# A change to a kernel

A Trainium2 kernel in raw Bass. Each change is traced through the code before it is run; then its result is given, and at the end why.

## The inputs

From the reference program:

~~~python
D_MODEL = 1024
BATCH = 1
SEQ = 512
DEPTH = 1
HEAD_DIM = 64
N_FOX_HEADS = 8
N_SB_HEADS = 8
FOX_WIDTH = N_FOX_HEADS * HEAD_DIM
SB_WIDTH = N_SB_HEADS * HEAD_DIM
N_GROUPS = 4
EXPERTS_PER_GROUP = 4
N_EXPERTS = N_GROUPS * EXPERTS_PER_GROUP
TOP_K_EXPERTS = 2
D_FF_EXPERT = D_MODEL // 2
Q_BLOCK = 128
RMS_EPS = 1e-6
N_MOD = 6
IN_SPLITS = (
    FOX_WIDTH, 2 * FOX_WIDTH, 3 * FOX_WIDTH,
    3 * FOX_WIDTH + N_FOX_HEADS,
    3 * FOX_WIDTH + N_FOX_HEADS + SB_WIDTH,
    3 * FOX_WIDTH + N_FOX_HEADS + 2 * SB_WIDTH,
    3 * FOX_WIDTH + N_FOX_HEADS + 3 * SB_WIDTH,
    3 * FOX_WIDTH + N_FOX_HEADS + 3 * SB_WIDTH + D_MODEL,
)
N_IN = 3 * FOX_WIDTH + N_FOX_HEADS + 3 * SB_WIDTH + 2 * D_MODEL
DEPTH_2 = 2
N_A_LAYERS = (DEPTH_2 + 1) // 2
N_C_LAYERS = DEPTH_2 // 2
D_FF = 4 * D_MODEL
EPS = 1e-6
NEG = -1e30
CONV_WIDTH = D_MODEL // 2
CONV_GROUPS = 8
CONV_K = 3
MLA_HEADS = 8
MLA_NOPE = 64
MLA_ROPE = 32
MLA_V = 64
MLA_KV_RANK = 256
ROPE_THETA = 10000.0
def setup_inputs(seed=0):
    out = dict(first_inputs(seed))
    for name, value in second_inputs(seed + 1).items():
        if name != "x":
            out[name + "_2"] = value
    return out
def setup_inputs(seed=0):
    import zlib
    import numpy as np
    out = dict(_drawn_inputs(seed))
    spreads = {}
    factors = {'norm1_g': 5.952,
     'b_forget': 6.237,
     'norm2_g': 3.916,
     'router_group_b': 7.004,
     'router_expert_b': 8.0,
     'a_q_norm_2': 8.0,
     'a_kv_norm_2': 5.044,
     'c_cmp_pe_k_2': 8.0}
    for name, (base, spread) in spreads.items():
        noise = np.random.default_rng([zlib.crc32(name.encode()), seed]).standard_normal(out[name].shape)
        drawn = base * np.exp(spread * noise) if base else spread * noise
        out[name] = jnp.asarray(drawn.astype(out[name].dtype))
    for name, factor in factors.items():
        out[name] = (out[name] * factor).astype(out[name].dtype)
    return out
~~~

## The kernel

This version passes the check below. Parts that the changes do not touch are left out, as marked.

~~~python
import numpy as np
import concourse.bass as bass
from concourse import mybir
F32 = mybir.dt.float32
F32R = mybir.dt.float32r
BF16 = mybir.dt.bfloat16
I32 = mybir.dt.int32
ALU = mybir.AluOpType
ACT = mybir.ActivationFunctionType
AX = mybir.AxisListType
P = 128
D = 1024
T = 512
NT = T // P
ND = D // P
# ... lines 16 to 27 left out
MLA_H, NOPE, ROPE_D = 8, 64, 32
QK_D = NOPE + ROPE_D
# ... lines 30 to 33 left out
FF = 4 * D
# ... lines 35 to 38 left out
for _name, _rows in VECS:
    VEC_AT[_name] = _n
# ... lines 41 to 43 left out
CH = {}
_n = 0
for _name, _rows in [("mod", 24), ("qkv", 12), ("gates", 12), ("wout", 4), ("moe", 96), ("ain", 10),
                     ("qup", 3), ("kvup", 1), ("aout", 4), ("up0", 16), ("down0", 16), ("cin", 10),
                     ("cout", 4), ("up1", 16), ("down1", 16)]:
    CH[_name] = _n
    _n += _rows
GR = {}
_n = 2
for _name, _rows in [("mod", 12), ("qkv", 6), ("gates", 8), ("wout", 2), ("ain", 6),
                     ("qup", 2), ("kvup", 2), ("aout", 2), ("up0", 8), ("down0", 2), ("cin", 6),
                     ("cout", 2), ("up1", 8), ("down1", 2)]:
    GR[_name] = _n
    _n += _rows
GU_AT = [0, 4, 10, 16]
DN_AT = [8, 14, 20, 22]
# ... lines 60 to 67 stand in the diff
AHEAD = 16
def constants():
    f = np.float32
    p = np.arange(P)[:, None]
    j = np.arange(T)[None, :] - (T - P)
    ident = np.eye(P, dtype=f)
    caus = np.where(j <= p, 0.0, MASKED).astype(f)
    dist = np.where(j <= p, p - j, FAR).astype(f)
    strict = np.where(np.arange(P)[None, :] < p, 0.0, MASKED).astype(f)
    tok = np.arange(T).reshape(NT, P).T.astype(f)
    starts = np.arange(NCMP) * CMP_STRIDE
    centre = (starts + (CMP_LEN - 1) / 2.0).astype(f)
# ... lines 80 to 99 left out
def program(nc, a, out, stop=99):
# ... lines 101 to 104 left out
    X = sb("X", [P, NT, D])
    ht_at = nc.sbuf_base
    HT = sb("HT", [P, ND, T])
    HTH = nc.alloc_sbuf_tensor_at("HTH", [P, ND, T], F32R, offset=ht_at)
    HTL = sb("HTL", [P, ND, T], F32R)
# ... lines 110 to 113 left out
    NAT = sb("NAT", [P, NT, D])
# ... lines 115 to 119 left out
    SW = sb("SW", [P, ND, SW_N])
    ROW = sb("ROW", [P, D])
    COLS = sb("COLS", [P, NVEC])
    MCOLS = sb("MCOLS", [P, 48])
    GS = sb("GS", [P, 2, ND])
# ... lines 125 to 139 left out
    mod_dram = nc.dram_tensor("mod_scratch", (1, 6 * D), F32).ap()
    disp = nc.dram_tensor("dispatch_rows", (ROWS + P, D), F32).ap()
    back = nc.dram_tensor("expert_rows", (ROWS, D), F32).ap()
# ... lines 143 to 156 left out
    def part_no(stage, part, turn=0, per_turn=0):
        return SPLIT[stage] + part + turn * per_turn
# ... lines 159 to 187 left out
    o_tp, o_ht = sem("O_transposed"), sem("OT_written")
# ... lines 189 to 191 left out
    x_tp, x_ht, gu_done, silu_done, act_done, a_tp, a_ht, down_done, y_ev = (
        sem(f"moe_{x}") for x in ("rows_transposed", "rows_T", "gate_up", "silu", "act",
                                  "act_transposed", "act_T", "down", "y_copied"))
# ... lines 195 to 205 left out
    ADAB, MODR = BIG[0:1, 0:6 * D], BIG[0:1, 6 * D:12 * D]
    VROWS, MROWS = BIG[0:NVEC, 12 * D:12 * D + P], BIG[0:48, 12 * D + P:12 * D + 2 * P]
    TMPB = BIG[:, 12 * D + 2 * P:12 * D + 3 * P]
# ... lines 209 to 211 left out
    OT, MT, SIG = big(0, ND, T), big(4096, ND, T), big(8192, 8, T)
    GBS = NAT[:, :, T:D]
# ... lines 214 to 222 left out
    YG = big(0, 8, D)
    ZERO = BIG[:, 15360:16384]
    FINAL_ROW = BIG[:, 8192:8192 + D]
    GBT, GCT, HVT, CQ, CKV = big(0, 4, T), big(2048, 4, T), big(4096, 4, T), big(6144, 6, T), big(9216, 2, T)
    YC, QM, KN, KM = GBT, big(2048, MLA_H, T), big(6144, NT, MLA_H, QK_D), big(12288, MLA_H, T)
    KRN, KR2, RT = big(10240, NT, 32), big(10368, NT, 32), big(10496, 3, 512)
    OT2, SQ = big(6144, 4, T), NAT
# ... lines 230 to 233 left out
    KGH, KGL = HTH, HTL
    MN = NAT
    CONV = big(12288, 4, T)
    Q2, KG, VG = big(0, ND, T), [big(4096, 4, T), big(6144, 4, T)], [big(8192, NT, 256), big(9216, NT, 256)]
# ... lines 238 to 241 left out
    H1 = big(0, FF // P, T)
# ... lines 243 to 276 left out
    with block as blk:
        @blk.sync
        def _(sp):
# ... lines 280 to 298 left out
            for g, c0 in enumerate([0, 512, 1024, 1544, 2056, 2568]):
                halves(CH["qkv"] + 2 * g, w_in, c0)
            if stop < 3:
                return
            for half in range(2):
                n = CH["gates"] + 6 * half
# ... lines 305 to 308 left out
            for half in range(2):
                halves(CH["wout"] + 2 * half, a["w_out"][0], half * W)
            if stop < 4:
                return
            with sp.Fori(0, EXPERTS // 4) as i:
                for e in range(4):
# ... lines 315 to 317 left out
                    for m in range(4):
                        w = a["expert_w_gate"] if m < 2 else a["expert_w_up"]
                        load(CH["moe"] + GU_AT[e] + m, expert(w, e, KK * (m % 2), 0), turn=i, per_turn=24)
                    for d in DOWN_AFTER[e]:
                        for half in range(2):
                            load(CH["moe"] + DN_AT[d] + half, expert(a["expert_w_down"], d, 0, half * W),
# ... lines 324 to 338 left out
            for g in range(5):
                halves(CH["ain"] + 2 * g, aw, g * W)
            qup = a["a_w_q_up_2"][0]
            load(CH["qup"], tall(qup, 0, 0))
            load(CH["qup"] + 1, tall(qup, 4, 0, 2), 2)
            load(CH["qup"] + 2, tall(qup, 0, W, 6, 256), 6, 256)
            load(CH["kvup"], tall(a["a_w_kv_up_2"][0], 0, 0, 2, 1024), 2, 1024)
            for half in range(2):
                halves(CH["aout"] + 2 * half, a["a_w_out_2"][0], half * W)
            def mlp(layer):
                w1, w2 = a["mlp_w1_2"][layer], a["mlp_w2_2"][layer]
                with sp.Fori(0, 2) as i:
                    for g in range(4):
                        for h in range(2):
                            load(CH[f"up{layer}"] + 2 * g + h,
                                 w1[h * KK * P:(h + 1) * KK * P, bass.ds(i * (4 * W) + g * W, W)]
                                 .rearrange("(t p) n -> p t n", p=P), turn=i, per_turn=8)
                with sp.Fori(0, 2) as i:
                    for m in range(8):
                        load(CH[f"down{layer}"] + m, w2[m * KK * P:(m + 1) * KK * P, bass.ds(i * W, W)]
# ... lines 359 to 363 left out
            for g in range(5):
                halves(CH["cin"] + 2 * g, cw, g * W)
            for half in range(2):
                halves(CH["cout"] + 2 * half, a["c_w_out_2"][0], half * W)
# ... lines 368 to 373 left out
        NORM_LOW = {name: ND * (n + 1) for n, name in enumerate(["qkv", "ain", "up0", "cin", "up1"])}
# ... lines 375 to 401 left out
        def move_probs(eng, copy, kind, n0, it, U, u, i, b):
# ... lines 403 to 405 left out
            rows = m[0][1]
            src = PB[4 + u % 2][0:rows, 0:len(m) * P]
            copy(PT[0:rows, u % 2, 0:len(m), :], src.rearrange("p (a b) -> p a b", b=P)).then_inc(ev[u % 2], 1)
        def splitter(split, stage, chunks, turn=0, parts_a_turn=0, chunks_a_turn=0):
            done = [0]
            def upto(n):
                while done[0] < min(n, 2 * len(chunks)):
                    q = done[0]
                    split(stage, q, chunks[q // 2], turn, parts_a_turn, chunks_a_turn)
                    done[0] += 1
            return upto
        def chunk_list(stage, count):
            return [CH[stage] + m for m in range(count)]
# ... lines 419 to 426 stand in the diff
            def link(ins):
                ins.then_inc(act_chain, 1)
                chain[0] += 1
                act.wait_ge(act_chain, chain[0])
            def first(dst, src):
                act.dma_start(dst, src).then_inc(loaded, 16)
            def rest(dst, src):
                act.dma_start(dst, src).then_inc(loaded_rest, 16)
            def later(dst, src):
                act.dma_start(dst, src).then_inc(aux_in, 16)
            def gain_row(src):
# ... lines 438 to 440 left out
            for name, rows in VECS:
# ... lines 442 to 444 left out
                first(VROWS[VEC_AT[name]:VEC_AT[name] + rows, :], src.rearrange("a (r p) -> (a r) p", p=P))
# ... lines 446 to 456 left out
            rest(BIG[:, 12 * D + 3 * P:12 * D + 4 * P], a["k_caus"][:, T - P:T])
            rest(COS[:, :, :], a["k_cos"].rearrange("p (a b) -> p a b", a=NT))
            rest(SIN[:, :, :], a["k_sin"].rearrange("p (a b) -> p a b", a=NT))
            for s in range(2):
                act.wait_ge(acc_free[s], GR["qkv"] // 2)
# ... lines 462 to 465 left out
            gain_row(row_on_all(mod_dram[0, 2 * D:3 * D]))
# ... lines 467 to 481 left out
            def affine(gain, shift, split=True):
                for d in range(0, ND, 2):
                    act.wait_ge(n_tp, tps[0] + d + 1)
                    bias = shift[:, d:d + 1] if shift is not None else 0.0
                    if split:
                        nc.scalar.activation(EXACT[d], PB[d][:, :], ACT.Identity, bias=bias, scale=gain[:, d:d + 1])
                        nc.scalar.activation(HTH[:, d, :], PB[d][:, :], ACT.Identity, bias=bias,
                                             scale=gain[:, d:d + 1]).then_inc(norm_high[0], 1)
                        continue
                    nc.scalar.activation(HT[:, d, :], PB[d][:, :], ACT.Identity, bias=bias,
                                         scale=gain[:, d:d + 1]).then_inc(n_ht, 1)
                tps[0] += ND
            def split(stage, q, n, turn, parts_a_turn, chunks_a_turn):
                act.wait_ge(arrived[n % SLOTS], slot_count(n, turn, chunks_a_turn))
# ... lines 496 to 503 stand in the diff
                for b in range(banks):
                    ins = nc.scalar.activation(dst(b), PB[b][:, 0:width], func, scale=scale)
                ins.then_inc(acc_free[0], 1)
            def pair_highs(kind, it, p):
                u0, U = ATT[kind][0], len(units(kind))
                used = AHEAD + u0 + it * U - U + 8 * (p + 1)
                wait_apart(act, qk, used)
                q, k = (QA, KA) if kind == "fox" else (QB, KB)
                for m, src in enumerate((q, k)):
                    at_ = bass.ds(it * 2 + p, 1)
                    ins = nc.scalar.copy(PAIR_H[p][:, m, :], src[:, at_, :].rearrange("p a b -> p (a b)"))
                ins.then_inc(pair_high, 1)
                if kind == "fox":
                    wait_apart(act, scored, used)
                    nc.scalar.copy(GBS[:, 2 * p:2 * p + 2, :], GB[:, bass.ds(it * 4 + 2 * p, 2), :]).then_inc(sums_in, 1)
            def attention(kind):
# ... lines 520 to 522 left out
                with act.Fori(0, turns) as it:
                    n0 = AHEAD + u0 + it * U
                    for s in range(U + lag):
# ... lines 526 to 541 left out
                        if s >= lag:
                            u, h, i, b = us[s - lag]
                            if evac_by_scalar(u, i):
                                move_probs(act, nc.scalar.copy, kind, n0, it, U, u, i, b)
            def heads_T(base, dst, count):
                for d in range(0, count, 2):
                    act.wait_ge(o_tp, base + d + 1)
                    nc.scalar.copy(dst[:, d, :], PB[d][:, :]).then_inc(o_ht, 1)
# ... lines 550 to 552 left out
            g = GR["qkv"]
            upto = splitter(split, "qkv", chunk_list("qkv", 12))
# ... lines 555 to 568 left out
            for h in range(0, NH1, 2):
                act.wait_ge(fg_mm, h + 2)
                nc.scalar.copy(GB[:, h, :], PB[h][:, :])
# ... lines 572 to 576 left out
            meet(act, "act")
            heads_T(0, OT, ND)
            if stop < 3:
                return
            meet(act, "act")
            g = GR["gates"]
            upto = splitter(split, "gates", GATE_CHUNKS)
            for half in range(2):
                for m in range(2):
                    upto(8 * half + 4 * m + 5)
                    act.wait_ge(acc_free[1], (g + 4 * half) // 2)
                    if half:
# ... lines 589 to 594 stand in the diff
            later(FIRSTK, a["k_first"])
            later(BASE, a["k_base"])
            later(TRI, a["k_tri"])
            later(SPK, a["k_spare"])
            gain_row(row_on_all(mod_dram[0, 5 * D:6 * D]))
            stats(X)
            affine(GS[:, 1, :], MCOLS[:, 24:32], split=False)
            act.wait_ge(r_exp_in, 1)
            nc.scalar.activation(RG[:, 1], RG[:, 0], ACT.Exp)
            nc.scalar.activation(RG[:, 9, :, 0:1], RG[:, 8, :, 0:1], ACT.Exp).then_inc(r_exp, 1)
            meet(act, "act")
# ... lines 606 to 616 left out
            def result(E, e, before):
                act.wait_ge(down_done, E + 1)
                act.wait_ge(y_out[e % 2], (before + 1) * 16)
                nc.scalar.copy(YN[e % 2][:, 0:W], PB[5][:, :])
                nc.scalar.copy(YN[e % 2][:, W:D], PB[6][:, :]).then_inc(y_ev, 1)
            expert(0, 0)
            with act.Fori(0, EXPERTS // 4) as it:
                for e in range(4):
                    E = it * 4 + e
# ... lines 626 to 630 left out
            with act.Fori(0, SPARE) as t:
                with act.If(t < n_spare):
                    E = t + EXPERTS
# ... lines 634 to 643 left out
            g = GR["ain"]
            upto = splitter(split, "ain", chunk_list("ain", 10))
# ... lines 646 to 659 left out
            evac(GR["kvup"], lambda b: KVN[:, b, 0:W])
            act.wait_ge(acc_done, GR["kvup"] + 2)
            later(CAUS, a["k_caus"])
            gain_row(row_on_all(a["norm_mix_post_2"][0]))
            for h in range(0, MLA_H, 2):
                act.wait_ge(m_tp, h + 1)
                nc.scalar.mul(QM[0:QK_D, h, :], PB[h][0:QK_D, :], QK_D ** -0.5).then_inc(m_ht, 1)
            for h in range(0, MLA_H, 2):
                act.wait_ge(m_tp, MLA_H + h + 1)
                nc.scalar.copy(KM[0:QK_D, h, :], PB[h][0:QK_D, :]).then_inc(m_ht, 1)
            meet(act, "act")
# ... lines 671 to 677 stand in the diff
                stats(X, fresh=True)
                gain_row(row_on_all(a["norm_mlp_post_2"][layer]))
                v = VEC_AT["norm_mlp_pre_2"] + 8 * layer
                affine(COLS[:, v:v + 8], None)
                g = GR[f"up{layer}"]
                with act.Fori(0, 2) as it:
                    upto = splitter(split, f"up{layer}", chunk_list(f"up{layer}", 8), it, 16, 8)
                    for m in (0, 2):
                        upto(4 * m + 6)
                        wait_apart(act, acc_done, g + m + 1 + it * 4)
                        for b in range(4):
                            dst = H1[:, bass.ds(it * 16 + 4 * m + b, 1), :].rearrange("p a b -> p (a b)")
# ... lines 690 to 692 left out
                        dst = H1[:, bass.ds(it * 16 + 4 * m, 4), :]
# ... lines 694 to 696 left out
                upto = splitter(split, f"down{layer}", chunk_list(f"down{layer}", 16))
                upto(18)
                evac(GR[f"down{layer}"], lambda b: MN[:, b, 0:W])
                upto(32)
                projection_in(GR[f"down{layer}"])
# ... lines 702 to 715 left out
            g = GR["cin"]
            upto = splitter(split, "cin", chunk_list("cin", 10))
            upto(6)
            act.wait_ge(norm_low, NORM_LOW["cin"])
# ... lines 720 to 727 left out
            for j in range(2):
                nc.scalar.copy(KG[1][0:DH, 2 * j, :], PB[j][0:DH, :])
                nc.scalar.copy(KG[1][DH:P, 2 * j + 1, :], PB[j][DH:P, :])
                ins = nc.scalar.copy(VG[1][:, 2 * j:2 * j + 2, :], PB[2 + j][:, :].rearrange("p (a b) -> p a b", a=2))
# ... lines 732 to 740 left out
            for g in range(NSA_G):
                for m in range(2):
                    nc.scalar.copy(KGH[:, 2 * g + m, :], KG[m][:, g, :]).then_inc(kg_high, 1)
# ... lines 744 to 746 left out
                    act.wait_ge(c_mm, 2 + 2 * m + par + 1)
                    nc.scalar.activation(HD[:, m, 2 * par:2 * par + 2, :].rearrange("p a b -> p (a b)"),
                                         PB[2 * m + par][0:DH, 0:2 * NCMP], ACT.Gelu_apprx_tanh,
                                         bias=BC[:, m:m + 1]).then_inc(c_act, 1)
            act.wait_ge(c_dve, 4)
            act.dma_start(KC[DH:P, :, :], KC[0:DH, :, :]).then_inc(c_dup, 16)
            act.wait_ge(c_dup, 80)
            nc.scalar.copy(KCH[:, :, :], KC[:, :, :]).then_inc(kg_high, 1)
            meet(act, "act")
            later(DIST, a["k_dist"])
            meet(act, "act")
# ... lines 758 to 764 stand in the diff
            chain = [0]
            def link(ins):
                ins.then_inc(pool_chain, 1)
                chain[0] += 1
                pool.wait_ge(pool_chain, chain[0])
            nc.gpsimd.memset(ZERO, 0.0).then_inc(zeroed, 1)
            meet(pool, "pool")
            highs = [0]
            def low_parts():
                for d in range(ND):
                    pool.wait_ge(norm_high[d % 2], highs[0] + d // 2 + 1)
                    nc.gpsimd.tensor_tensor(HTL[:, d, :], EXACT[d], HTH[:, d, :].bitcast(F32), ALU.subtract).then_inc(norm_low, 1)
                highs[0] += ND // 2
# ... lines 778 to 801 left out
            def pair_lows(kind, before, q, k):
                with pool.Fori(0, ATT[kind][1]) as it:
                    for p in range(2):
                        wait_apart(pool, pair_high, before + it * 2 + p + 1)
                        for m, src in enumerate((q, k)):
                            ins = nc.gpsimd.tensor_tensor(PAIR_L[p][:, m, :], one(src, it * 2 + p),
                                                          PAIR_H[p][:, m, :].bitcast(F32), ALU.subtract)
# ... lines 809 to 836 left out
            with pool.Fori(0, EXPERTS // 4) as it:
                for e in range(4):
                    E = it * 4 + e
# ... lines 840 to 845 left out
            with pool.Fori(0, SPARE) as t:
                with pool.If(t < n_spare):
                    E = t + EXPERTS
# ... lines 849 to 860 left out
            g = GR["ain"]
# ... lines 862 to 884 left out
            for g in range(NSA_G):
                for m in range(2):
                    pool.wait_ge(kg_high, 2 * g + m + 1)
                    n = 2 * g + m
                    nc.gpsimd.tensor_tensor(KGL[:, n, :], KG[m][:, g, :], KGH[:, n, :].bitcast(F32), ALU.subtract)
            pool.wait_ge(kg_high, 9)
            nc.gpsimd.tensor_tensor(KCL[:, :, :], KC[:, :, :], KCH[:, :, :].bitcast(F32), ALU.subtract)
# ... lines 892 to 895 left out
            with pool.Fori(0, turns) as it:
                nc.gpsimd.tensor_copy(SLS[:, :], SLOPE[:, bass.ds(it * NSA_R, NSA_R)]).then_inc(sls_ready, 1)
                wait_apart(pool, sls_ready, it + 1)
                for r in range(NSA_R):
# ... lines 900 to 905 left out
                    nc.gpsimd.tensor_tensor(QST[r][other, :], q[own, :], QST[r][own, :].bitcast(F32), ALU.subtract).then_inc(q_ready, 1)
# ... lines 907 to 917 left out
        def _(pe):
# ... lines 919 to 924 left out
            def group(g, c, kind, src, chunks=2, turn=0, groups_a_turn=0, chunks_a_turn=0, k_base=0,
                      k_total=None, opens=True, closes=True):
                if opens:
                    await_set(g, turn, groups_a_turn)
                for m in range(chunks):
                    await_chunk(c + m, turn, chunks_a_turn)
                    w = slot(c + m)
                    for b in range(4):
                        for k in range(KK):
                            kk = k_base + m * KK + k
                            if kind == "T":
                                lhs, rhs = w[:, k, b * P:(b + 1) * P], src[:, kk, :]
                            else:
                                lhs, rhs = src[:, kk, b * P:(b + 1) * P], w[:, k, :]
                            ins = pe.matmul(PB[4 * (g % 2) + b][:, :], lhs, rhs,
                                            start=(opens and m == 0 and k == 0),
                                            stop=(closes and m == chunks - 1 and k == KK - 1))
                            if b == 0 and k == 0:
                                begin(ins, c + m)
                if closes:
                    ins.then_inc(acc_done, 1)
# ... lines 946 to 952 left out
            def split_group(g, stage, q0, kind, parts=4, turn=0, groups_a_turn=0, parts_a_turn=0, wait_norm=None):
                await_set(g, turn, groups_a_turn)
                for m in range(parts):
                    q = q0 + m
                    pe.wait_ge(low_ready, part_no(stage, q, turn, parts_a_turn) + 1)
                    w = (WH[:, q % 2], WL[:, q % 2])
                    for b in range(4):
                        for k in range(2):
                            kk = 2 * (q % 2) + k if kind == "D" else 2 * m + k
                            if wait_norm is not None and (b == 0 or m == 0 and k == 0):
                                pe.wait_ge(norm_low, wait_norm - ND + max(kk, b) + 1)
                            for n, ins in enumerate(three(PB[4 * (g % 2) + b][:, :], w, k, (HTH, HTL), kk, kind,
                                                          slice(b * P, (b + 1) * P), m == 0 and k == 0,
                                                          m == parts - 1 and k == 1)):
                                if b == 0 and k == 0 and n == 0:
                                    ins.then_inc(part_begun, 1)
                                if b == 0 and k == 0 and n == 1 and q % 2 == 0:
                                    begin(ins, None)
                ins.then_inc(acc_done, 1)
# ... lines 972 to 994 left out
            rows = [0]
            def rows_to_T():
                for d in range(ND):
                    for i in range(NT):
                        if d == 0:
                            pe.wait_ge(n_xn, rows[0] * NT + i + 1)
                        ins = pe.transpose(PB[d][:, i * P:(i + 1) * P], NAT[:, i, d * P:(d + 1) * P], IDENT[:, :])
                    ins.then_inc(n_tp, 1)
                rows[0] += 1
# ... lines 1004 to 1050 left out
            for m, kind in enumerate("TTNTTN"):
                split_group(GR["qkv"] + m, "qkv", 4 * m, kind, wait_norm=NORM_LOW["qkv"] if m == 0 else None)
# ... lines 1053 to 1055 left out
            for k in range(ND):
                for n, x in enumerate((HTH, HTL)):
                    ins = pe.matmul(PB[0][0:NH1, :], SW[:, k, SW_FA:SW_FA + NH1], x[:, k, :].bitcast(F32),
                                    start=(k == 0 and n == 0), stop=(k == ND - 1 and n == 1))
# ... lines 1060 to 1075 left out
            meet(pe, "pe")
            heads_T(ND)
            pe.wait_ge(o_ht, ND)
            if stop < 3:
                return
            meet(pe, "pe")
            for half in range(2):
                c, g = CH["gates"] + 6 * half, GR["gates"] + 4 * half
                split_group(g, "gates", 8 * half, "T")
                group(g + 1, c + 2, "T", OT, chunks=1)
                split_group(g + 2, "gates", 8 * half + 4, "T")
# ... lines 1087 to 1093 stand in the diff
            for i in range(NT):
                for k in range(ND):
                    ins = pe.matmul(PB[0][:, i * 32:i * 32 + 20], HT[:, k, i * P:(i + 1) * P], SW[:, k, SW_RG:SW_N],
                                    start=(k == 0), stop=(k == ND - 1))
            ins.then_inc(r_mm, 1)
            pe.wait_ge(r_oh, 1)
            for i in range(NT):
                for m in range(i + 1):
                    pe.matmul(PB[1][:, i * EXPERTS:(i + 1) * EXPERTS], TRI if m == i else ONES[:, 0:P], OH[:, 2, m, :],
                              start=(m == 0), stop=(m == i))
            for i in range(NT):
                ins = pe.matmul(PB[2][:, 0:EXPERTS], ONES[:, 0:P], OH[:, 2, i, :], start=(i == 0), stop=(i == NT - 1))
# ... lines 1106 to 1109 left out
            def rows_T(E, e, before):
                pe.wait_ge(xs_in[e % 2], (before + 1) * 16)
                for d in range(ND):
# ... lines 1113 to 1130 left out
            def down(E, e, weights, starts):
# ... lines 1132 to 1141 left out
            with pe.Fori(0, EXPERTS // 4) as it:
                def ring(at):
                    def chunk(m):
                        await_chunk(CH["moe"] + at + m, it, 24)
                        return slot(CH["moe"] + at + m)
                    return chunk
                for e in range(4):
                    gate_up(it * 4 + e, e, ring(GU_AT[e]), True)
                    for n, d in enumerate(DOWN_AFTER[e]):
# ... lines 1151 to 1153 left out
                        down(it * 4 + d, d, ring(DN_AT[d]), True)
# ... lines 1155 to 1157 left out
            with pe.Fori(0, SPARE) as t:
                with pe.If(t < n_spare):
                    E = t + EXPERTS
# ... lines 1161 to 1164 left out
                    down(E, 0, lambda m: SPW[:, 4 + m], False)
# ... lines 1166 to 1169 left out
            for m in range(5):
                split_group(GR["ain"] + m, "ain", 4 * m, "T", wait_norm=NORM_LOW["ain"] if m == 0 else None)
            g = GR["ain"] + 5
            await_set(g)
            for i in range(NT):
                for k in range(ND):
                    for n, x in enumerate((HTH, HTL)):
                        ins = pe.matmul(PB[4][:, i * 32:(i + 1) * 32], x[:, k, i * P:(i + 1) * P].bitcast(F32),
                                        SW[:, k, SW_KR:SW_KR + 32], start=(k == 0 and n == 0), stop=(k == ND - 1 and n == 1))
# ... lines 1179 to 1189 left out
            g, c = GR["qup"], CH["qup"]
# ... lines 1191 to 1211 left out
            g, c = GR["kvup"], CH["kvup"]
# ... lines 1213 to 1229 left out
                        pe.wait_ge(m_ht, MLA_H)
                    for i in range(NT):
                        src = QN[:, i, h * QK_D:(h + 1) * QK_D] if m == 0 else KN[:, i, h, :]
                        ins = pe.transpose(PB[h][0:QK_D, i * P:(i + 1) * P], src, IDENT[:, :])
                    ins.then_inc(m_tp, 1)
            meet(pe, "pe")
            attention("mla", lambda it, h, i, b, nk: [(QS[0:QK_D, h, i * P:(i + 1) * P],
                                                       KM[0:QK_D, bass.ds(it * 2 + h, 1), 0:nk].rearrange("p a b -> p (a b)"))],
                      lambda it, h, b, j, n: KVN[:, j, bass.ds((it * 2 + h) * P + NOPE, DH)],
                      lambda it, h: pe.wait_ge(heads_in, it + NH1 + 1) if h == 0 else None)
            meet(pe, "pe")
# ... lines 1241 to 1249 stand in the diff
                with pe.Fori(0, 2) as it:
                    for m in range(4):
                        split_group(GR[f"up{layer}"] + m, f"up{layer}", 4 * m, "T", turn=it, groups_a_turn=4, parts_a_turn=16)
                meet(pe, "pe")
                for half in range(2):
                    split_group(GR[f"down{layer}"] + half, f"down{layer}", 16 * half, "D", parts=16)
            mlp(0)
            if stop < 7:
                return
            rows_to_T()
            g = GR["cin"]
            for m in range(3):
                split_group(g + m, "cin", 4 * m, "T", wait_norm=NORM_LOW["cin"] if m == 0 else None)
            for m in range(3, 5):
                await_set(g + m)
                bank = 4 * ((g + m) % 2)
                for n in range(4):
                    q = 4 * m + n
                    pe.wait_ge(low_ready, part_no("cin", q) + 1)
                    w = (WH[:, q % 2], WL[:, q % 2])
                    wv = tuple(t[:, :, 256:512] for t in w)
                    for b in range(2 + NT):
                        for k in range(2):
                            kk, ends = 2 * n + k, (n == 0 and k == 0, n == 3 and k == 1)
                            if b < 2:
                                mms = three(PB[bank + b][:, :], w, k, (HTH, HTL), kk, "T", slice(b * P, (b + 1) * P), *ends)
                            else:
                                i = b - 2
                                ends = (ends[0] and i % 2 == 0, ends[1] and i % 2 == 1)
                                mms = three(PB[bank + 2 + i // 2][:, (i % 2) * 256:(i % 2) * 256 + 256], wv, k, (HTH, HTL),
                                            kk, "N", slice(i * P, (i + 1) * P), *ends)
# ... lines 1281 to 1288 left out
            for i in range(NT):
                for k in range(ND):
                    for n, x in enumerate((HTH, HTL)):
                        ins = pe.matmul(PB[bank][:, i * 48:(i + 1) * 48], x[:, k, i * P:(i + 1) * P].bitcast(F32),
                                        SW[:, k, SW_GT:SW_GT + 48], start=(k == 0 and n == 0), stop=(k == ND - 1 and n == 1))
# ... lines 1294 to 1322 left out
                q = QST[h][:, i * P:(i + 1) * P]
                if b == 0:
                    return [(q, one_of(keys_, it, NCMP + 1)) for keys_ in (KCH, KCL)]
                return [(q, one_of(keys_, it * 2 + b - 1, nk)) for keys_ in (KGH, KGL)]
            def one_of(v, n, width):
                return v[:, bass.ds(n, 1), 0:width].rearrange("p a b -> p (a b)")
            def nsa_v(it, h, b, j, n):
                if b == 0:
                    return VCS[:, 0, :]
                return VG[b - 1][:, j, bass.ds(it * DH, DH)]
            attention("nsa", nsa_products, nsa_v, lambda it, h: pe.wait_ge(q_ready, it * NSA_R + h + 1))
            meet(pe, "pe")
# ... lines 1335 to 1341 stand in the diff
            chain = [0]
            def link(ins):
                ins.then_inc(dve_chain, 1)
                chain[0] += 1
                dve.wait_ge(dve_chain, chain[0])
            V = nc.vector
            for s in (scored, normed, ev[0], ev[1]):
                dve.sem_inc(s, AHEAD)
            for s in (acc_free[0], acc_free[1], act_done):
                dve.sem_inc(s, 1)
            V.memset(ONES[:, :], 1.0)
# ... lines 1353 to 1363 left out
            V.tensor_copy(CMB[:, :], BIG[:, 12 * D + 3 * P:12 * D + 4 * P])
# ... lines 1365 to 1369 left out
                                       in1=COLS[:, norm:norm + 8], op0=ALU.add, op1=ALU.mult)
            meet(dve, "dve")
            def stats():
                k = norm_no["dve"]
                norm_no["dve"] += 1
                dve.wait_ge(n_sq, NT * (k + 1))
                V.tensor_scalar(MS, SS, 1.0 / D, EPS, ALU.mult, ALU.add).then_inc(n_ms, 1)
                dve.wait_ge(n_rms, k + 1)
                V.reciprocal(RSTD, RMS).then_inc(n_rstd, 1)
                dve.wait_ge(n_rstd, k + 1)
            tps = [0]
# ... lines 1381 to 1389 stand in the diff
                for i in range(NT):
                    V.tensor_scalar(NAT[:, i, :], X[:, i, :], RSTD[:, i:i + 1], None, ALU.mult).then_inc(n_xn, 1)
                for d in range(1, ND, 2):
                    dve.wait_ge(n_tp, tps[0] + d + 1)
                    for dst in (EXACT[d], HTH[:, d, :]) if split else (HT[:, d, :],):
                        if shift is None:
                            ins = V.tensor_scalar(dst, PB[d][:, :], gain[:, d:d + 1], None, ALU.mult)
                        else:
                            ins = V.tensor_scalar(dst, PB[d][:, :], gain[:, d:d + 1], shift[:, d:d + 1], ALU.mult, ALU.add)
                    ins.then_inc(norm_high[1] if split else n_ht, 1)
                tps[0] += ND
# ... lines 1401 to 1467 left out
            def heads_T(base, dst, count):
                for d in range(1, count, 2):
                    dve.wait_ge(o_tp, base + d + 1)
                    V.tensor_copy(dst[:, d, :], PB[d][:, :]).then_inc(o_ht, 1)
            normed_T(GS[:, 0, :], MCOLS[:, 0:8])
            g = GR["qkv"]
            upto = splitter(split, "qkv", chunk_list("qkv", 12))
# ... lines 1475 to 1499 left out
            heads_T(0, OT, ND)
# ... lines 1501 to 1503 left out
            g = GR["gates"]
            upto = splitter(split, "gates", GATE_CHUNKS)
            for half in range(2):
                for m in range(2):
# ... lines 1508 to 1511 left out
                    for b in range(4):
                        dst = MT[:, 4 * half + b, :]
                        if m == 0:
                            ins = V.tensor_tensor(dst, PB[4 + b][:, :], SIG[:, b, :], ALU.mult)
                        else:
                            ins = V.tensor_tensor(SIG[:, 4 + b, :], PB[4 + b][:, :], SIG[:, 4 + b, :], ALU.mult)
                    ins.then_inc(acc_free[1], 1)
                    if m == 1:
                        dve.wait_ge(acc_free[1], (n + 1) // 2 + 1)
                        for b in range(4):
                            dst = MT[:, 4 * half + b, :]
                            ins = V.tensor_tensor(dst, dst, SIG[:, 4 + b, :], ALU.add)
# ... lines 1524 to 1530 stand in the diff
                for b in range(NT):
                    ins = V.tensor_tensor(SCORE[:, b, :], PB[4 * half + b][:, :], ROW[:, at_], ALU.mult)
                ins.then_inc(acc_free[half], 1)
                dve.wait_ge(acc_free[half], g // 2 + 1)
                for b in range(NT):
                    link(V.tensor_tensor(X[:, b, at_], X[:, b, at_], SCORE[:, b, :], ALU.add))
            meet(dve, "dve")
            normed_T(GS[:, 1, :], MCOLS[:, 24:32], split=False)
            dve.wait_ge(aux_in, AUX["router"])
            dve.wait_ge(r_mm, 1)
            for i in range(NT):
                link(V.tensor_tensor(RL[:, i, :], PB[0][:, i * 32:i * 32 + 20], RBIAS, ALU.add))
            def on4(v):
                return v.unsqueeze(2).broadcast_to([P, NT, 4])
            def pick(vals, diff, key, top, onehot):
                link(V.tensor_reduce(top[:, :, 0], vals, AX.X, ALU.max))
                link(V.tensor_tensor(diff, vals, on4(top[:, :, 0]), ALU.subtract))
# ... lines 1548 to 1560 left out
            V.tensor_tensor(D2[:, :, 0], TOP2[:, :, 0], TOP[:, :, 0], ALU.subtract).then_inc(r_exp_in, 1)
# ... lines 1562 to 1579 left out
            link(V.tensor_tensor(sh, cs, te, ALU.subtract))
            link(V.tensor_scalar(sh, sh, float(P), float(EXPERTS * P - P), ALU.mult, ALU.add))
            link(V.tensor_tensor(sh, sh, BASE, ALU.subtract))
# ... lines 1583 to 1623 left out
            with dve.Fori(0, SPARE) as t:
                with dve.If(t < n_spare):
                    E = t + EXPERTS
# ... lines 1627 to 1646 left out
            g = GR["ain"]
            upto = splitter(split, "ain", chunk_list("ain", 10))
# ... lines 1649 to 1665 left out
            def rope(v, heads, out_):
# ... lines 1667 to 1677 left out
                link(V.tensor_tensor(tmp[0], tmp[0], tmp[1], ALU.subtract))
# ... lines 1679 to 1685 left out
            for k in range(4):
# ... lines 1687 to 1693 left out
                link(V.tensor_tensor(YC[:, k, :], GBT[:, k, :], y, ALU.mult))
            evac(GR["qup"] + 1, lambda b: QN[:, b, W:768], width=256)
            evac(GR["kvup"] + 1, lambda b: KVN[:, b, W:D])
            dve.wait_ge(acc_free[0], GR["qup"] // 2 + 1)
            rope(QN.rearrange("p t (h d) -> p t h d", h=MLA_H), MLA_H, None).then_inc(m_qn, 1)
            for m in range(2):
                for h in range(1, MLA_H, 2):
                    dve.wait_ge(m_tp, m * MLA_H + h + 1)
                    if m == 0:
                        V.tensor_scalar(QM[0:QK_D, h, :], PB[h][0:QK_D, :], QK_D ** -0.5, None, ALU.mult).then_inc(m_ht, 1)
                    else:
                        V.tensor_copy(KM[0:QK_D, h, :], PB[h][0:QK_D, :]).then_inc(m_ht, 1)
            meet(dve, "dve")
            dve.wait_ge(aux_in, AUX["caus"])
            attention("mla", lambda it, h, i, b, nk: CAUS[:, T - P - i * P:T],
# ... lines 1709 to 1714 stand in the diff
                dve.wait_ge(row_in, ROW_NO[row])
                for i in range(NT):
                    link(V.scalar_tensor_tensor(out=MN[:, i, :], in0=MN[:, i, :], scalar=RSTD[:, i:i + 1], in1=ROW[:, :],
                                                op0=ALU.mult, op1=ALU.mult))
                    V.tensor_tensor(X[:, i, :], X[:, i, :], MN[:, i, :], ALU.add).then_inc(x_rows, 1)
            def mlp(layer):
                add_normed(f"post{layer}")
                v = VEC_AT["norm_mlp_pre_2"] + 8 * layer
                normed_T(COLS[:, v:v + 8], None)
                g = GR[f"up{layer}"]
                with dve.Fori(0, 2) as it:
                    upto = splitter(split, f"up{layer}", chunk_list(f"up{layer}", 8), it, 16, 8)
                    for m in (1, 3):
                        upto(4 * m + 6)
                        dve.wait_ge(acc_done, g + m + 1 + it * 4)
                        for b in range(4):
                            dst = H1[:, bass.ds(it * 16 + 4 * m + b, 1), :].rearrange("p a b -> p (a b)")
# ... lines 1732 to 1734 left out
                        dst = H1[:, bass.ds(it * 16 + 4 * m, 4), :]
                        V.tensor_tensor(dst, dst, dst, ALU.mult)
                meet(dve, "dve")
                upto = splitter(split, f"down{layer}", chunk_list(f"down{layer}", 16))
                upto(32)
                evac(GR[f"down{layer}"] + 1, lambda b: MN[:, b, W:D])
# ... lines 1741 to 1745 left out
            g = GR["cin"]
            upto = splitter(split, "cin", chunk_list("cin", 10))
# ... lines 1748 to 1767 left out
            dve.wait_ge(c_mm, 7)
            V.tensor_copy(KC[0:DH, :, 0:NCMP].rearrange("p (b a) n -> p a b n", a=2),
                          PB[7][0:DH, 0:4 * NCMP].rearrange("p (a b n) -> p a b n", a=2, b=2)).then_inc(c_dve, 1)
            dve.wait_ge(c_mm, 8)
            V.tensor_copy(VC[:, :, :].rearrange("p (b a) n -> p a b n", a=2),
                          PB[6][0:NCMP, 0:4 * DH].rearrange("p (a b n) -> p a b n", a=2, b=2)).then_inc(c_dve, 1)
            meet(dve, "dve")
            dve.wait_ge(aux_in, AUX["dist"])
            meet(dve, "dve")
            def nsa_bias_of(it, h, i, b, nk):
                return CBIAS[:, h, i * NCMP:(i + 1) * NCMP] if b == 0 else BIAS[:, h, T - P - i * P:T]
# ... lines 1779 to 1784 stand in the diff
            dve.sem_inc(stored, 1)
        @blk.sync
        def _(sp):
            if stop < 99:
                return
            sp.wait_ge(stored, 1)
            sp.dma_start(out[0].rearrange("(i p) d -> p i d", p=P), X[:, :, :]).then_inc(stored, 16)
            sp.wait_ge(stored, 17)
_INS = ["x", "c", "ada_w", "ada_b", "norm1_g", "w_in", "b_forget", "w_branch_fox", "w_branch_sb", "w_out", "norm2_g",
        "router_group_w", "router_group_b", "router_expert_w", "router_expert_b", "expert_w_gate", "expert_w_up",
        "expert_w_down", "final_g", "norm_mix_pre_2", "norm_mix_post_2", "norm_mlp_pre_2", "norm_mlp_post_2",
        "mlp_w1_2", "mlp_w2_2", "a_w_in_2", "a_conv_w_2", "a_q_norm_2", "a_w_q_up_2", "a_kv_norm_2", "a_w_kv_up_2",
        "a_w_out_2", "c_w_in_2", "c_cmp_pe_k_2", "c_cmp_w1_k_2", "c_cmp_w2_k_2", "c_cmp_pe_v_2", "c_cmp_w1_v_2",
        "c_cmp_w2_v_2", "c_w_out_2"]
def kernel(**inputs):
# ... lines 1800 to 1808 left out
    out = nc.dram_tensor("out", (1, T, D), F32, kind="ExternalOutput").ap()
# ... lines 1810 to 1812 left out
~~~

## The check

Each version is built for the chip and then run in the instruction-level simulator with its race detector on. The run must end, and the outputs must be finite and agree with the reference within bounds. A version can fail by a data race, a semaphore race, a deadlock, NaN or inf, wrong values, a read of memory that it has not written, or a refusal by the build. The simulator fills memory that was never written with NaN and refuses most reads of bytes that still belong to an earlier tile.

## Change 1, to the kernel above

~~~diff
--- before.py
+++ after.py
@@ -60,8 +60,8 @@
 DOWN_AFTER = [[], [0], [1], [2, 3]]
 SPLIT = {}
 _n = 0
-for _name, _chunks in [("qkv", 12), ("gates", 8), ("ain", 10), ("up0", 16), ("down0", 16), ("cin", 10), ("up1", 16),
-                       ("down1", 16)]:
+for _name, _chunks in [("qkv", 12), ("gates", 8), ("wout", 4), ("ain", 10), ("aout", 4), ("up0", 16), ("down0", 16),
+                       ("cin", 10), ("cout", 4), ("up1", 16), ("down1", 16)]:
     SPLIT[_name] = _n
     _n += 2 * _chunks
 FOX0, SB0, MLA0, NSA0 = 0, 32, 64, 96
@@ -419,8 +419,13 @@
         GATE_CHUNKS = [CH["gates"] + m for m in (0, 1, 3, 4, 6, 7, 9, 10)]
         def halves_of(n, q):
             return slot(n)[:, 2 * (q % 2):2 * (q % 2) + 2, :]
-        def h1_part(q):
-            return H1[:, 2 * (q % 16):2 * (q % 16) + 2, :]
+        def tiles_of(v, q):
+            return v[:, 2 * q:2 * q + 2, :]
+        INPUTS = {
+            "wout": lambda q: tiles_of(MT, q % 4), "cout": lambda q: tiles_of(OT, q % 4),
+            "aout": lambda q: tiles_of(YC if q % 4 < 2 else OT2, q % 2),
+            "down0": lambda q: tiles_of(H1, q % 16), "down1": lambda q: tiles_of(H1, q % 16),
+        }
         @blk.scalar
         def _(act):
             chain = [0]
@@ -496,8 +501,8 @@
                 if SPLIT[stage] + q > 1:
                     act.wait_ge(part_begun, part_no(stage, q, turn, parts_a_turn))
                 ins = nc.scalar.copy(WH[:, q % 2], halves_of(n, q))
-                if stage.startswith("down"):
-                    ins = nc.scalar.copy(HTH[:, 2 * (q % 2):2 * (q % 2) + 2, :], h1_part(q))
+                if stage in INPUTS:
+                    ins = nc.scalar.copy(HTH[:, 2 * (q % 2):2 * (q % 2) + 2, :], INPUTS[stage](q))
                 ins.then_inc(high_ready, 1)
             def evac(g, dst, func=ACT.Copy, scale=1.0, banks=4, width=T):
                 act.wait_ge(acc_done, g + 1)
@@ -589,6 +594,8 @@
                         act.wait_ge(half_merged, half)
                     evac(g + 4 * half + 2 * m, lambda b: SIG[:, 4 * m + b, :], ACT.Sigmoid)
             meet(act, "act")
+            upto = splitter(split, "wout", chunk_list("wout", 4))
+            upto(8)
             meet(act, "act")
             later(RBIAS[:, 0:4], row_on_all(a["router_group_b"][0]))
             later(RBIAS[:, 4:20], row_on_all(a["router_expert_b"][0]))
@@ -671,7 +678,11 @@
             attention("mla")
             meet(act, "act")
             heads_T(8, OT2, 4)
+            act.wait_ge(o_ht, ND + 4)
+            upto = splitter(split, "aout", chunk_list("aout", 4))
+            upto(6)
             evac(GR["aout"], lambda b: MN[:, b, 0:W])
+            upto(8)
             def mlp(layer):
                 projection_in(GR["aout" if layer == 0 else "cout"])
                 stats(MN, KVN)
@@ -758,7 +769,11 @@
             attention("nsa")
             meet(act, "act")
             heads_T(12, OT, ND)
+            act.wait_ge(o_ht, 2 * ND + 4)
+            upto = splitter(split, "cout", chunk_list("cout", 4))
+            upto(6)
             evac(GR["cout"], lambda b: MN[:, b, 0:W])
+            upto(8)
             mlp(1)
         @blk.gpsimd
         def _(pool):
@@ -1087,7 +1102,7 @@
                 group(g + 3, c + 5, "T", OT, chunks=1, k_base=4)
             meet(pe, "pe")
             for half in range(2):
-                group(GR["wout"] + half, CH["wout"] + 2 * half, "N", MT)
+                split_group(GR["wout"] + half, "wout", 4 * half, "D")
             meet(pe, "pe")
             rows_to_T()
             pe.wait_ge(n_ht, ND)
@@ -1241,9 +1256,7 @@
             heads_T(4)
             pe.wait_ge(o_ht, ND + 4)
             for half in range(2):
-                g, c = GR["aout"] + half, CH["aout"] + 2 * half
-                group(g, c, "N", YC, chunks=1, closes=False)
-                group(g, c + 1, "N", OT2, chunks=1, opens=False)
+                split_group(GR["aout"] + half, "aout", 4 * half, "D")
             def mlp(layer):
                 rows_to_T()
                 pe.wait_ge(norm_low, NORM_LOW[f"up{layer}"])
@@ -1335,7 +1348,7 @@
             heads_T(ND)
             pe.wait_ge(o_ht, 2 * ND + 4)
             for half in range(2):
-                group(GR["cout"] + half, CH["cout"] + 2 * half, "N", OT)
+                split_group(GR["cout"] + half, "cout", 4 * half, "D")
             mlp(1)
         @blk.vector
         def _(dve):
@@ -1381,9 +1394,9 @@
             def split(stage, q, n, turn, parts_a_turn, chunks_a_turn):
                 dve.wait_ge(high_ready, part_no(stage, q, turn, parts_a_turn) + 1)
                 ins = V.tensor_tensor(WL[:, q % 2], halves_of(n, q), WH[:, q % 2].bitcast(F32), ALU.subtract)
-                if stage.startswith("down"):
+                if stage in INPUTS:
                     rows = slice(2 * (q % 2), 2 * (q % 2) + 2)
-                    ins = V.tensor_tensor(HTL[:, rows, :], h1_part(q), HTH[:, rows, :].bitcast(F32), ALU.subtract)
+                    ins = V.tensor_tensor(HTL[:, rows, :], INPUTS[stage](q), HTH[:, rows, :].bitcast(F32), ALU.subtract)
                 ins.then_inc(low_ready, 1)
             def normed_T(gain, shift, split=True):
                 stats()
@@ -1524,7 +1537,9 @@
                         ins.then_inc(half_merged, 1)
             meet(dve, "dve")
             dve.wait_ge(row_in, ROW_NO["gate1"])
+            upto = splitter(split, "wout", chunk_list("wout", 4))
             for half in range(2):
+                upto(6 + 2 * half)
                 g = GR["wout"] + half
                 dve.wait_ge(acc_done, g + 1)
                 at_ = slice(half * W, (half + 1) * W)
@@ -1709,6 +1724,8 @@
                       lambda it, h, i: NAT[:, i, bass.ds((it * 2 + h) * DH, DH)])
             meet(dve, "dve")
             heads_T(8, OT2, 4)
+            upto = splitter(split, "aout", chunk_list("aout", 4))
+            upto(8)
             evac(GR["aout"] + 1, lambda b: MN[:, b, W:D])
             def add_normed(row):
                 stats()
@@ -1779,6 +1796,8 @@
             attention("nsa", nsa_bias_of, lambda it, h, i: NAT[:, i, bass.ds((it * NSA_R + h) * DH, DH)])
             meet(dve, "dve")
             heads_T(12, OT, ND)
+            upto = splitter(split, "cout", chunk_list("cout", 4))
+            upto(8)
             evac(GR["cout"] + 1, lambda b: MN[:, b, W:D])
             mlp(1)
             dve.drain()
~~~

### Trace

1. The hunks, in order.
- `SPLIT`: adds wout (4 chunks), aout (4) and cout (4); later offsets move.
- `tiles_of` and `INPUTS` replace `h1_part`: they name MT, OT, YC, OT2 and H1.
- ACT `split`: the `down` test becomes `stage in INPUTS`; it writes WH and HTH rows, and increments `high_ready`.
- ACT wout: `upto(8)` between two meets.
- ACT aout and cout: a wait on `o_ht`, `upto(6)`, evac, `upto(8)`.
- PE: `group` becomes `split_group(..., "D")` for wout, aout and cout.
- DVE `split`: writes WL and HTL rows, increments `low_ready`.
- DVE wout: `upto(6 + 2 * half)`; aout and cout: `upto(8)` before evac.

2. `SPLIT` numbers. A stage takes 2 parts per chunk: qkv 0, gates 24, wout 40, ain 48, aout 68, up0 76, down0 108, cin 140, cout 160, up1 168, down1 200, total 232. Does this order match execution? PE runs qkv, gates, wout, the experts, ain, aout, mlp(0), cin, cout, mlp(1). The counting semaphores advance in the same order. ACT, DVE and PE all use `part_no`, which takes its offset from `SPLIT`, so no absolute number is left behind on the printed lines.

3. Which weights meet which input tile? For wout, half 1, m = 3: q = 7, chunk CH["wout"] + 3, rows 2..3 of the slot, so contraction tiles 6 and 7. `tiles_of(MT, q % 4)` with 7 % 4 = 3 gives MT tiles 6:8. For q = 4 it gives tiles 0:2 with chunk 2, the first chunk of half 1. PE kind "D" takes `kk = 2 * (q % 2) + k`, which is rows 2 and 3 of HTH for q = 7, the rows that ACT filled.
For aout, q % 4 = 0, 1 takes YC tiles 0:2 and 2:4, and 2, 3 takes OT2 tiles 0:2 and 2:4. The removed code used `YC` with chunk c and `OT2` with c + 1; the same pairing. For cout `tiles_of(OT, q % 4)` covers 8 tiles.

4. PSUM and accumulation. GR: gates 20, wout 28, aout 40; cout is also even, since every row count in GR is even. So half 0 uses banks 0-3 and half 1 banks 4-7. `m == 0 and k == 0` opens and `m == parts - 1 and k == 1` closes; parts is 4, so each bank has one group. The outputs stay [128, 512], one bank. `acc_done` is incremented once per half, as `group` did with `closes`. The two-call aout form with `closes=False` also gave one increment. The counts agree.

5. Slot release. `begin` was called once per chunk in `group`. In `split_group` it is called at `q % 2 == 0`, so twice per half, once per chunk: the same count. Can a DMA overwrite a slot still being read by ACT or DVE? The begin of chunk c comes after PE passed `low_ready` for every part of chunk c - 1, and each low increment follows the ACT copy through `high_ready`. The begin therefore still means that the chunk before is consumed. The body of `begin` is left out; gates already mixes both kinds of calls.

6. WH and WL reuse. Part 2 of wout writes WH[:, 0], last read by part 0. ACT waits `part_begun` >= 42, met by the first matmul of part 1, number 41. The Trainium skill states that matmuls start and complete in program order, so all matmuls of part 0 are done. DVE follows through `high_ready`. HTH and HTL rows use the same index q % 2.

7. First parts of each stage. wout part 0 overwrites HTH rows 0:2. Last gates part 39 reads rows 6 and 7, and ACT, DVE and PE all pass a meet between. At aout, the earlier readers include ain matmuls and, through KVN in HT's bytes, mla attention, with meets after both. At cout, KGH and KGL are HTH and HTL, read by nsa attention; `meet(act, "act")`, `meet(pe, "pe")` and `meet(dve, "dve")` follow it before the heads. The body of `meet` is left out, but it already carried such hand-overs of BIG regions.

8. Are the new inputs written before ACT and DVE read them? MT is written by DVE before its meet, and ACT reads after it. OT2 has even tiles from ACT and odd tiles from DVE. ACT waits `o_ht` >= 12: 8 from the first heads plus 4. cout waits 20: 8 + 4 + 8. DVE reads ACT's even tiles only after `high_ready`, which ACT raises after that wait; its own odd writes were counted in the same wait, which also closes the same-engine read-after-write. YC, big(0..2048), does not meet QM (from 2048), OT2 (6144..8192) or KM (from 12288). OT at cout is 0..4096, over the spent Q2.

9. Could the split order deadlock at aout? ACT does parts 0..5. Part 5 waits for part 4's begin, at 73. PE begins part 4 after finishing half 0 and after `await_set` for banks 4-7, which needs the DVE evac of kvup, done earlier. Low 4 needs only high 4, which needs part 3 begun. So ACT reaches evac without PE needing that evac. Parts 6 and 7 follow: high 6 waits for part 5 begun, and high 7 for part 6. DVE runs all eight lows, then waits `acc_done` for half 1. No cycle; cout is identical.

10. Could wout deadlock? DVE does lows 0..5, waits for half 0, multiplies and frees set 0, then does lows 6 and 7. ACT's high 7 waits for part 6 begun, which needs low 6; DVE reaches that after half 0, whose parts 0..3 are complete. Its own chain waits need nothing from ACT. ACT then arrives at its second meet.

11. The norm after aout or cout. The affine writes HTH and DVE/Pool write HTL for up0. Each write of HTH waits `n_tp`, raised by PE transposes issued after the aout matmuls, and Pool waits `norm_high`. Old parts are therefore read out. After wout, HT overlaps HTH, and there a meet stands as well.

12. Legality. An ACT copy of fp32 [128, 2, 512] into F32R and a DVE subtract into HTL are the operations already used for `down`; all operands are in SBUF and start at partition 0. Nothing is allocated.

13. Hidden aliasing. In wout, DVE writes `SCORE[:, b, :]` in half 0 while WH and WL hold live parts. The definitions of SCORE, WH and WL are in lines left out, so an overlap cannot be shown or excluded. aout and cout run next to up0 and up1, which use WH and WL, and have no such neighbour.

14. Weighing. No printed line gives a failure. The riskiest new access is DVE's read of OT2 and OT tiles with the rewrite of HTH/HTL; it is closed by `act.wait_ge(o_ht, ND + 4)` for OT2, by `act.wait_ge(o_ht, 2 * ND + 4)` for OT, and by the `part_begun` wait. The remaining doubt is the unseen placement of SCORE against WH and WL. The forecast is a pass.

Verdict before the run: it passes the check (chance of passing: 84 in 100).

### Result

The version passed the check.

## Why change 1 passed

A near version deadlocked:

~~~text
DeadlockException: Deadlock detected!
simulate(): machine quiescent with 7 timeline(s) still parked — deadlock:
  The program has branches, so an instruction said to be still to come may never run.
  Core 0: PE is stuck at I-5785 (EventSemaphore, just before kernel.py:967): met (Sem110) is 27 and must be >= 28. PL I-3211 (Drain, just before kernel.py:839) would add 1, but PL is stuck at it; 40 more instructions would add to it.
  Core 0: ACT is stuck at I-1405 (TensorCopy, kernel.py:503): part_begun (Sem117) is 40 and must be >= 41. PE I-5786 (Matmult, kernel.py:967) would add 1, but comes 1 instruction after I-5785, where PE is stuck; 159 more instructions would add to it.
[cut]
~~~

From that version to this one:

~~~diff
--- before.py
+++ after.py
@@ -594,7 +594,7 @@
                         act.wait_ge(half_merged, half)
                     evac(g + 4 * half + 2 * m, lambda b: SIG[:, 4 * m + b, :], ACT.Sigmoid)
+            meet(act, "act")
             upto = splitter(split, "wout", chunk_list("wout", 4))
             upto(8)
-            meet(act, "act")
             meet(act, "act")
             later(RBIAS[:, 0:4], row_on_all(a["router_group_b"][0]))
~~~

The easiest place to break was the wout split against the rendezvous before it. ACT runs `meet(act, "act")` first, then `upto(8)`. PE runs `meet(pe, "pe")`, then `split_group(GR["wout"] + half, "wout", 4 * half, "D")`.

Part 0 of wout is number 40, so its wait `part_begun` >= 40 is met by the 40 parts of qkv and gates. Part 1 waits for 41, which only the first wout matmul supplies, and PE issues that after its meet. The first `meet(act, "act")` must therefore stand before `upto(8)`.

The near version had both ACT meets after it. Its message fits: ACT is parked with `part_begun` at 40, needing 41. PE is parked with `met` at 27, needing 28, and the matmul that would add 1 comes one instruction later. ACT's missing arrival is likely the lacking count; the message names only a PL Drain as a would-be adder, and the body of `meet` is left out.

The rule comes from the code and the message: a part's wait must not stand before a meet that the engine signalling it has still to pass before it signals.

With the meet moved, ACT arrives, PE starts part 40, and parts 1 to 7 follow.

The trace in hindsight. The forecast was right. Step 10 decided the wout hand-over, but tested only the loop between ACT, DVE and PE. It never asked whether part 1's wait at 41 could stand before PE's meet, which is the near version's deadlock; step 7 used the meet only to order HTH rows. Step 11 is false in "DVE/Pool write HTL for up0": in the printed lines Pool's `low_parts` writes it, and DVE's `split` writes HTL only for stages in INPUTS, which lacks up0. The totals in steps 2, 4, 8 and 9 recount correctly. Steps 5, 7 and 13 rested partly on left-out lines. The pass, with the race detector on, settles step 13's doubt about SCORE for the simulator only; a chip run was not run.

To carry over. When a producer loop with a wait on a consumer's progress is added beside an all-engine meet, find the first part whose wait needs the new consumer work. Check that the producer's meet comes before that wait if the consumer must meet first.
